# A change to a kernel

A Trainium2 kernel in raw Bass. Each change is traced through the code before it is run; then its result is given, and at the end why.

## The inputs

From the reference program:

~~~python
D_MODEL = 1024
BATCH = 1
SEQ = 256
DEPTH = 1
ATTN_GROUPS = ((128, 1), (512, 4), (2048, 16))
N_ATTN_GROUPS = len(ATTN_GROUPS)
ATTN_HEADS = 8
ATTN_HEAD_DIM = D_MODEL // 16
ATTN_GROUP_WIDTH = ATTN_HEADS * ATTN_HEAD_DIM
ATTN_QKV_WIDTH = N_ATTN_GROUPS * ATTN_GROUP_WIDTH
RET_HEADS = 4
RET_KEY_DIM = D_MODEL // 8
RET_VALUE_DIM = 2 * RET_KEY_DIM
RET_QK_WIDTH = RET_HEADS * RET_KEY_DIM
RET_V_WIDTH = RET_HEADS * RET_VALUE_DIM
RET_CHUNK = 128
N_BRANCHES = 2
IN_SPLITS = (ATTN_QKV_WIDTH, ATTN_QKV_WIDTH, ATTN_QKV_WIDTH,
             RET_QK_WIDTH, RET_QK_WIDTH, RET_V_WIDTH, RET_V_WIDTH,
             D_MODEL, D_MODEL)
IN_WIDTH = sum(IN_SPLITS)
N_EXPERT_GROUPS = 4
EXPERTS_PER_GROUP = 8
N_EXPERTS = N_EXPERT_GROUPS * EXPERTS_PER_GROUP
TOP_K_IN_GROUP = 2
EXPERT_FF = D_MODEL // 2
EPS = 1e-6
kernel_name = "hybrid_dilated_attn_retention_hmoe_block"
_drawn_inputs = setup_inputs
def setup_inputs(seed: int = 0) -> dict:
    key = jax.random.key(seed)
    ks = jax.random.split(key, 16)
    f32 = jnp.float32
    nrm = lambda k, shape, fan_in: jax.random.normal(k, shape, f32) * (fan_in ** -0.5)
    gain = lambda k, shape: 1.0 + 0.01 * jax.random.normal(k, shape, f32)
    return {
        "x": jax.random.normal(ks[0], (BATCH, SEQ, D_MODEL), f32),
        "g_mix": gain(ks[1], (DEPTH, D_MODEL)),
        "w_in": nrm(ks[2], (DEPTH, D_MODEL, IN_WIDTH), D_MODEL),
        "w_attn_branch": nrm(ks[3], (DEPTH, ATTN_GROUP_WIDTH, D_MODEL), ATTN_GROUP_WIDTH),
        "w_ret_branch": nrm(ks[4], (DEPTH, RET_V_WIDTH, D_MODEL), RET_V_WIDTH),
        "w_out": nrm(ks[5], (DEPTH, D_MODEL, D_MODEL), D_MODEL),
        "g_ffn": gain(ks[6], (DEPTH, D_MODEL)),
        "w_group_router": nrm(ks[7], (DEPTH, D_MODEL, N_EXPERT_GROUPS), D_MODEL),
        "b_group_router": 0.01 * jax.random.normal(ks[8], (DEPTH, N_EXPERT_GROUPS), f32),
        "w_expert_router": nrm(ks[9], (DEPTH, D_MODEL, N_EXPERTS), D_MODEL),
        "b_expert_router": 0.01 * jax.random.normal(ks[10], (DEPTH, N_EXPERTS), f32),
        "w_gate": nrm(ks[11], (DEPTH, N_EXPERTS, D_MODEL, EXPERT_FF), D_MODEL),
        "w_up": nrm(ks[12], (DEPTH, N_EXPERTS, D_MODEL, EXPERT_FF), D_MODEL),
        "w_down": nrm(ks[13], (DEPTH, N_EXPERTS, EXPERT_FF, D_MODEL), EXPERT_FF),
        "g_final": gain(ks[14], (D_MODEL,)),
    }
def setup_inputs(seed=0):
    import zlib
    import numpy as np
    out = dict(_drawn_inputs(seed))
    spreads = {}
    factors = {'b_group_router': 3.907, 'b_expert_router': 8.0, 'g_final': 33.124, 'g_ffn': 3.133}
    for name, (base, spread) in spreads.items():
        noise = np.random.default_rng([zlib.crc32(name.encode()), seed]).standard_normal(out[name].shape)
        drawn = base * np.exp(spread * noise) if base else spread * noise
        out[name] = __import__('jax').numpy.asarray(drawn.astype(out[name].dtype))
    for name, factor in factors.items():
        out[name] = (out[name] * factor).astype(out[name].dtype)
    return out
~~~

## The kernel

This version passes the check below. Parts that the changes do not touch are left out, as marked.

~~~python
from contextlib import ExitStack
import numpy as np
import concourse.bass as bass
from concourse import mybir
ALU = mybir.AluOpType
ACT = mybir.ActivationFunctionType
AX_X = mybir.AxisListType.X
F32 = mybir.dt.float32
F32R = mybir.dt.float32r
I32 = mybir.dt.int32
U32 = mybir.dt.uint32
BF16 = mybir.dt.bfloat16
P = 128
# ... lines 14 to 17 left out
N_GROUPS = 4
PER_GROUP = 8
EPS = 1e-6
SLOTS = 32
TEAM = 4
MASKED = -1e30
D3_PIECES = ((0, 2), (2, 3), (3, 4))
def chain(eng, sem, base):
    count = [0]
    def link(ins):
        count[0] += 1
        ins.then_inc(sem, 1)
        eng.wait_ge(sem, base + count[0])
    return link, count
def hybrid_block(nc, x, g_mix, w_in, w_attn, w_ret, w_out, g_ffn, w_router, b_router,
                 w_gate, w_up, w_down, g_final, out):
    T, D = x.shape
    TT = T // P
    KT = D // P
# ... lines 37 to 40 left out
    E, _, FF = w_gate.shape
    FT = FF // P
    NP = E // TEAM
    PAIRS = HEADS // 2
    NR = N_GROUPS + E
# ... lines 46 to 70 left out
    with ExitStack() as ctx:
        def sb(name, shape, dt=F32):
            return ctx.enter_context(nc.sbuf_tensor(name, shape, dt))
        def sem(name):
            return ctx.enter_context(nc.semaphore(name))
        ps = ctx.enter_context(nc.psum_tensor("ps", [P, 8, 512], F32))
# ... lines 77 to 87 left out
        hn = sb("hn", [P, TT, KT, P])
# ... lines 89 to 93 left out
        ident = sb("ident", [P, P])
        before = sb("before", [P, P], BF16)
        ones = sb("ones", [P, P], BF16)
        ident_b = sb("ident_b", [NP, NP], BF16)
        expert_ids = sb("expert_ids", [P, E])
        gain_k = sb("gain_k", [P, KT])
        mix_k = sb("mix_k", [P, KT])
        gain_s = sb("gain_s", [P, KT])
# ... lines 102 to 107 left out
        rev_ids = sb("rev_ids", [P, NR])
# ... lines 109 to 137 left out
        normed = hn[:, :, :, :].rearrange("p a k q -> p (a k q)").rearrange("p (k t) -> p k t", k=KT)
# ... lines 139 to 149 left out
        h2T = take(KT * T).rearrange("p (k t) -> p k t", k=KT)
        take = carve([0])
        xg = take(KT * P).rearrange("p (k s) -> p k s", k=KT)
# ... lines 153 to 158 left out
        onehot = take(TT * P).rearrange("p (a s) -> p a s", a=TT)
# ... lines 160 to 171 left out
        wr = sb("wr", [P, KT, NR])
        br = sb("br", [P, NR])
        lg = sb("lg", [P, TT, NR])
        ra = sb("ra", [P, TT, NR])
        rb = sb("rb", [P, TT, NR])
        r1 = sb("r1", [P, 12, TT])
        top = sb("top", [P, TT, 8])
        top_at = sb("top_at", [P, TT, 8], U32)
# ... lines 180 to 185 stand in the diff
        fuller = sb("fuller", [NP, 1])
        begun = sb("begun", [NP, ROUNDS])
        rounds = sb("rounds", [NP, 1], BF16)
        sched = sb("sched", [1, 2, NP], I32)
        order = sb("order", [1, 2, PASSES], I32)
        last_pass = sb("last_pass", [1, 1], I32)
        started = decay[0:1, 0:2, :].rearrange("p a (n q) -> p (a n) q", q=NP)
# ... lines 193 to 198 stand in the diff
        s_wr = sem("s_wr")
        s_gk = sem("s_gk")
        s_mix = sem("s_mix")
        dist_done, dil_done, bias_done = sem("dist_done"), sem("dil_done"), sem("bias_done")
        ones_done, spread_done, roots_psum, roots_ev, normed_done = (sem("ones_done"), sem("spread_done"), sem("roots_psum"),
# ... lines 204 to 217 left out
        const_ready = sem("const_ready")
# ... lines 219 to 223 left out
        hn_done = sem("hn_done")
        hT_psum = sem("hT_psum")
        hT_act = sem("hT_act")
        hT_dve = sem("hT_dve")
# ... lines 228 to 241 left out
        roT_done, roT_hi, roT_lo = sem("roT_done"), sem("roT_hi"), sem("roT_lo")
        g_ready = sem("g_ready")
        bA_done, bR_done, bA_ev, b_tmp, b_sum = (sem("bA_done"), sem("bR_done"), sem("bA_ev"),
                                                 sem("b_tmp"), sem("b_sum"))
        b_hi, b_ready = sem("b_hi"), sem("b_ready")
# ... lines 247 to 252 stand in the diff
        gather_lo, gather_hi = sem("gather_lo"), sem("gather_hi")
        xg_ev = sem("xg_ev")
        gate_half, up_half = sem("gate_half"), sem("up_half")
        gate_done, up_done, silu_done, hid_ready = sem("gate_done"), sem("up_done"), sem("silu_done"), sem("hid_ready")
        hidT_done, hidT_ev = sem("hidT_done"), sem("hidT_ev")
        pgt_done, pgt_ev = sem("pgt_done"), sem("pgt_ev")
# ... lines 259 to 274 left out
        def parts(s, n, steps, in_place=False):
            both = (high_part[:, s, 0:n], low_part[:, s, 0:n]) if in_place else (split[:, s, 0, 0:n], split[:, s, 1, 0:n])
            return [one.rearrange("p (k n) -> p k n", k=steps) for one in both]
# ... lines 278 to 284 left out
        def final_pass(eng):
            return eng.value_load(last_pass[0:1, 0:1], min_val=NP - 1, max_val=PASSES - 1)
        def bank(b, n=512):
            return ps[:, b, 0:n]
        def banks(b, n=1024):
            return ps[:, b:b + 2, :].rearrange("p b n -> p (b n)")[:, 0:n]
        def s_cols(u):
            return (banks(4, UC[0]), banks(2, UC[0]), bank(6, UC[1]), bank(7, UC[1]))[u]
        block = ctx.enter_context(nc.Block())
        @block.sync
        def _(sp):
# ... lines 296 to 359 left out
            def load_last_down(p, done):
                for m, (f, end) in enumerate(D3_PIECES):
                    sp.wait_ge(up_done if m else up_half, done)
# ... lines 363 to 370 left out
            def refill(p, q, n, first=False):
                if first:
                    for h, done in enumerate((gate_half, gate_done)):
                        sp.wait_ge(done, 1)
# ... lines 375 to 419 left out
        def _(pool):
            link, _n = chain(pool, pool_chain, 0)
            link(pool.memset(ident[:, :], 0.0))
            pool.affine_select(out=ident[:, :], in_=ident[:, :], compare_op=ALU.not_equal, fill=1.0, base=0,
                               pattern=[[-1, P]], channel_multiplier=1).then_inc(const_ready, 1)
            pool.memset(half_neg[:, :], -0.5).then_inc(const_ready, 1)
# ... lines 426 to 430 left out
            pool.iota(dist_i[:, :], pattern=[[1, T]], base=-P, channel_multiplier=-1).then_inc(const_ready, 1)
# ... lines 432 to 438 left out
            pool.affine_select(out=before[:, :], in_=before[:, :], compare_op=ALU.is_gt, fill=0.0, base=0,
                               pattern=[[1, P]], channel_multiplier=-1).then_inc(const_ready, 1)
            pool.memset(ones[:, :], 1.0).then_inc(const_ready, 1)
            pool.iota(slot_ids[:, :], pattern=[[1, ROUNDS * SLOTS]], base=1, channel_multiplier=0,
                      allow_small_or_imprecise_dtypes=True).then_inc(const_ready, 1)
            pool.iota(rev_ids[:, :], pattern=[[-1, NR]], base=NR, channel_multiplier=0,
                      allow_small_or_imprecise_dtypes=True).then_inc(const_ready, 1)
            pool.iota(expert_ids[:, :], pattern=[[1, E]], base=0, channel_multiplier=0,
                      allow_small_or_imprecise_dtypes=True).then_inc(const_ready, 1)
            link(pool.memset(ident_b[:, :], 0.0))
            pool.affine_select(out=ident_b[:, :], in_=ident_b[:, :], compare_op=ALU.not_equal, fill=1.0, base=0,
                               pattern=[[-1, NP]], channel_multiplier=1).then_inc(const_ready, 1)
            pool.wait_ge(const_ready, 2)
# ... lines 452 to 471 left out
        def _(act):
# ... lines 473 to 484 left out
            def normed_high(m):
                act.wait_ge(normed_done, 2 * m + 2)
                act.activation(hT[:, 0, 2 * m:2 * m + 2, :], normed[:, 2 * m:2 * m + 2, :], ACT.Copy).then_inc(hT_act, 1)
            high(0, 0, W_A)
            act.wait_ge(roots_psum, 1)
            act.activation(roots, bank(4, T), ACT.Copy).then_inc(roots_ev, 1)
# ... lines 491 to 494 left out
            def attention(i, n_next):
# ... lines 496 to 514 left out
                act.activation(oAT[:, 0, at, :].rearrange("p a t -> p (a t)"), bank(4, T), ACT.Copy).then_inc(aoT_hi, 1)
# ... lines 516 to 526 left out
            for i in range(TWOS):
# ... lines 528 to 531 left out
                if i > 0:
                    turned_high(i - 1)
                    act.dma_start(wr[:, :, :], w_router.rearrange("(k p) n -> p k n", p=P)).then_inc(s_wr, 16)
                    act.dma_start(br[:, :], b_router.partition_broadcast(P)).then_inc(s_wr, 16)
                else:
                    act.dma_start(gain_k[:, :], g_ffn.rearrange("(k p) -> p k", p=P),
                                  allow_slow_non_contiguous=True).then_inc(s_gk, 16)
                    act.dma_start(gain_s[:, :], g_ffn.rearrange("(p k) -> p k", k=KT)).then_inc(s_gk, 16)
# ... lines 540 to 548 left out
            for q in range(GI):
# ... lines 550 to 552 left out
                for a, dst in ((0, gateA), (1, gateR)):
                    act.activation(dst[:, 2 * q:2 * q + 2, :].rearrange("p c t -> p (c t)"), bank(2 * (q % 2) + a),
# ... lines 555 to 560 left out
            for u, (a, e) in enumerate(MERGED):
                high(Q_OUT + u // CH, u % CH, W_B)
                act.wait_ge(b_sum, u + 1)
                act.activation(merged_hi[:, a:e, :], merged[:, a:e, :], ACT.Copy).then_inc(b_hi, 1)
            for s in range(1, CH):
                high(Q_OUT + 1, s, W_B)
            def square_rows(t):
                act.wait_ge(sq_done, TT + t)
                act.wait_ge(x2_ev, 2 * t + 2)
# ... lines 570 to 578 stand in the diff
                act.wait_ge(rstd_done, TT + t + 1)
                act.activation(hn[:, t, :, :], x2[:, t, :].rearrange("q (p k) -> q k p", k=KT), ACT.Copy,
                               scale=rstd[:, 1, t:t + 1]).then_inc(hn_done, 1)
            for t in range(TT):
                act.wait_ge(d_route, 1)
                act.activation(ra[:, t, 0:N_GROUPS], ra[:, t, 0:N_GROUPS], ACT.Exp,
                               accum_out=r1[:, 2, t:t + 1]).then_inc(gexp, 1)
            act.wait_ge(d_route, 2)
            act.activation(r1[:, 6, :], r1[:, 5, :], ACT.Exp).then_inc(e2exp, 1)
            def one_pass(n):
                act.wait_ge(gate_done, n + 1)
                act.activation(sg, bank(2), ACT.Silu).then_inc(silu_done, 1)
                act.wait_ge(hidT_done, n + 1)
                act.activation(hidT.rearrange("p f s -> p (f s)"), bank(0), ACT.Copy).then_inc(hidT_ev, 1)
                for h in range(2):
                    act.wait_ge(down_done[h], n + 1)
                    act.activation(yS[:, h * HALF:(h + 1) * HALF], bank(2 + h), ACT.Copy).then_inc(yS_ev[h], 1)
# ... lines 596 to 599 left out
            def square_half(h, t):
                ins = act.activation(junk[:, h * HALF:(h + 1) * HALF], bank(4 + 2 * t + h), ACT.Square,
# ... lines 602 to 615 left out
            for h in range(2):
                cols = slice(h * HALF, (h + 1) * HALF)
# ... lines 618 to 620 left out
        def _(dve):
            link, _n = chain(dve, dve_chain, 0)
            def low(Q, s, n):
                dve.wait_ge(hi_ready, CH * Q + s + 1)
                if is_in_place(Q):
                    dve.tensor_tensor(low_part[:, s, 0:n], raw(s, n), high_part[:, s, 0:n].bitcast(F32),
                                      ALU.subtract).then_inc(lo_ready, 1)
                else:
                    dve.tensor_tensor(split[:, s, 1, 0:n], raw(s, n), split[:, s, 0, 0:n].bitcast(F32),
                                      ALU.subtract).then_inc(lo_ready, 1)
# ... lines 631 to 636 left out
            dve.wait_ge(const_ready, 3)
            dve.wait_ge(dist_done, 1)
            for g in range(1, NG):
                link(dve.tensor_single_scalar(resid_i, dist_i, GROUPS[g][1] - 1, ALU.bitwise_and))
                link(dve.tensor_copy(resid_f, resid_i))
                dve.scalar_tensor_tensor(bias_t[:, g, :], resid_f, MASKED, dist, ALU.mult, ALU.add).then_inc(dil_done, 1)
                dve.wait_ge(dil_done, g)
            for t in range(TT):
                dve.wait_ge(sq_done, t + 1)
                dve.tensor_scalar(ms[:, 0, t:t + 1], ss[:, 0, t:t + 1], 1.0 / D, EPS, ALU.mult, ALU.add).then_inc(ms_done, 1)
                dve.wait_ge(rstd_done, t + 1)
                dve.tensor_scalar(spread[:, t, :], ident[:, :], rstd[:, 0, t:t + 1], None, ALU.mult).then_inc(spread_done, 1)
# ... lines 649 to 651 left out
            def norm_columns(m):
                dve.wait_ge(hT_psum, 3 if m < 2 else 4)
                for k in (2 * m, 2 * m + 1):
                    dve.scalar_tensor_tensor(normed[:, k, :], ps[:, k // 2, (k % 2) * T:(k % 2 + 1) * T], mix_k[:, k:k + 1],
                                             roots, ALU.mult, ALU.mult).then_inc(normed_done, 1)
            def normed_low(m):
                dve.wait_ge(hT_act, m + 1)
                dve.tensor_tensor(hT[:, 1, 2 * m:2 * m + 2, :], normed[:, 2 * m:2 * m + 2, :],
                                  hT[:, 0, 2 * m:2 * m + 2, :].bitcast(F32), ALU.subtract).then_inc(hT_dve, 1)
# ... lines 661 to 672 left out
            def attention(i, n_next):
# ... lines 674 to 680 left out
                def normalise(u):
                    dve.wait_ge(ap_ready, 4 * i + u + 1)
                    dve.reciprocal(rden[:, u:u + 1], den[:, u:u + 1]).then_inc(ap_rden, 1)
                    dve.wait_ge(ap_rden, 4 * i + u + 1)
                    dve.tensor_scalar(probs[u], probs[u], rden[:, u:u + 1], None, ALU.mult).then_inc(ap_norm, 1)
                for u in range(4):
                    span = T if u < 2 else P
                    dve.wait_ge(as_done, 4 * i + u + 1)
                    dve.scalar_tensor_tensor(probs[u].rearrange("p (g s) -> p g s", g=NG),
                                             bias_t[:, :, T - span:T], slope[:, u % 2:u % 2 + 1],
                                             s_cols(u).rearrange("p (g s) -> p g s", g=NG),
                                             ALU.mult, ALU.add).then_inc(as_chain, 1)
# ... lines 693 to 698 left out
                dve.tensor_scalar(slope[:, :], slope[:, :], 2.0 ** (-16.0 / HEADS), None, ALU.mult).then_inc(slope_chain, 1)
# ... lines 700 to 708 left out
                dve.tensor_tensor(oAT[:, 1, at, :].rearrange("p a t -> p (a t)"), bank(4, T),
                                  oAT[:, 0, at, :].bitcast(F32).rearrange("p a t -> p (a t)"),
                                  ALU.subtract).then_inc(aoT_lo, 1)
# ... lines 712 to 715 left out
            def turned_low(i):
                dve.wait_ge(roT_hi, i + 1)
                tiles = slice(4 * i, 4 * i + 4)
                dve.tensor_tensor(oRT[:, 1, tiles, :].rearrange("p a t -> p (a t)"), banks(4),
                                  oRT[:, 0, tiles, :].bitcast(F32).rearrange("p a t -> p (a t)"),
                                  ALU.subtract).then_inc(roT_lo, 1)
            for i in range(TWOS):
# ... lines 723 to 731 left out
                for j in range(2):
                    dve.wait_ge(rat_done, 2 * i + j + 1)
                    for c, n in ((0, T), (T, P)):
                        ins = dve.scalar_tensor_tensor(attR[j][:, c:c + n], ps[:, j, c:c + n], float(RK) ** -0.5,
# ... lines 736 to 748 left out
                dve.tensor_scalar(meanvar[:, :, 1], meanvar[:, :, 1], EPS, None, ALU.add).then_inc(rvar, 1)
# ... lines 750 to 759 left out
                dve.tensor_tensor(oR, oR, swish, ALU.mult).then_inc(r_out, 1)
                low(Q_RET + 3 + 3 * i, 3, n_next)
            for q in range(GI):
                for s in range(CH):
                    low(Q_GATE + 1 + q, s, W_G if q < GI - 1 else W_B)
                if q == 0:
# ... lines 766 to 768 left out
                    dve.tensor_tensor(wr[:, :, :], wr[:, :, :], gain_k[:, :].unsqueeze(2).to_broadcast([P, KT, NR]),
                                      ALU.mult).then_inc(wr_ready, 1)
# ... lines 771 to 773 left out
            for b in range(KT // 2):
# ... lines 775 to 778 left out
                dve.tensor_tensor(merged[:, 2 * b:2 * b + 2, :], ps[:, 4 + b, :].rearrange("p (c t) -> p c t", c=2),
                                  gateA[:, 2 * b:2 * b + 2, :], ALU.mult).then_inc(bA_ev, 1)
# ... lines 781 to 784 left out
            def weigh_branch(u):
# ... lines 786 to 791 left out
                dve.tensor_tensor(gateR[:, tiles, :], ps[:, 0:KT // 2, :].rearrange("p b (c t) -> p (b c) t", c=2)[:, tiles, :],
                                  gateR[:, tiles, :], ALU.mult).then_inc(b_tmp, 1)
            def add_branch(u):
                tiles = slice(*MERGED[u])
                dve.wait_ge(b_tmp, u + 1)
                dve.tensor_tensor(merged[:, tiles, :], merged[:, tiles, :], gateR[:, tiles, :], ALU.add).then_inc(b_sum, 1)
            def merged_low(u):
                tiles = slice(*MERGED[u])
                dve.wait_ge(b_hi, u + 1)
                dve.tensor_tensor(merged_lo[:, tiles, :], merged[:, tiles, :], merged_hi[:, tiles, :].bitcast(F32),
                                  ALU.subtract).then_inc(b_ready, 1)
# ... lines 803 to 823 left out
            for t in range(TT):
                for h in range(2):
                    if 2 * t + h < 3:
                        dve.wait_ge(proj_done, 2 * t + h + 1)
                    else:
# ... lines 829 to 879 stand in the diff
            def place_tokens(p, at):
                for t in range(TT):
                    dve.tensor_tensor(onehot[:, t, :].rearrange("p (j s) -> p j s", j=TEAM),
                                      slot_ids[:, bass.ds(at, SLOTS)].unsqueeze(1).to_broadcast([P, TEAM, SLOTS]),
                                      each(pos, t, p), ALU.is_equal).then_inc(P_built, 1)
            def weigh_tokens(p, n):
                dve.wait_ge(P_built, TT * n + TT)
                for t in range(TT):
# ... lines 888 to 899 stand in the diff
                dve.tensor_tensor(hid, sg, bank(3), ALU.mult).then_inc(hid_ready, 1)
# ... lines 901 to 925 stand in the diff
            dve.scalar_tensor_tensor(last_pass[:, :], ps[0:1, 3, NP - 1:NP], -1.0, sched[:, 1, NP - 1:NP],
                                     ALU.add, ALU.add).then_inc(sched_ready, 1)
            begins = sched[:, 1, :].unsqueeze(1).to_broadcast([1, PASSES, NP])
# ... lines 929 to 940 stand in the diff
            with dve.Fori(1, final_pass(dve) + 1) as n:
                p = dve.value_load(order[0:1, 0, bass.ds(n, 1)], min_val=0, max_val=NP - 1)
# ... lines 943 to 949 stand in the diff
                dve.tensor_tensor(res[:, t, cols], bank(4 + 2 * t + h), gain[:, cols], ALU.mult).then_inc(weighed[t], 1)
            dve.wait_ge(s_gain, 16)
            for t in range(TT):
                dve.wait_ge(sq_half, t + 1)
                weigh(0, t)
                dve.tensor_scalar(ms[:, 3, t:t + 1], ss[:, 3, t:t + 1], 1.0 / D, EPS, ALU.mult, ALU.add).then_inc(ms_half, 1)
            for t in range(TT):
                dve.wait_ge(ms_half, t + 1)
                dve.wait_ge(sq_done, 2 * TT + t + 1)
                dve.scalar_tensor_tensor(ms[:, 2, t:t + 1], ss[:, 2, t:t + 1], 1.0 / D, ms[:, 3, t:t + 1],
                                         ALU.mult, ALU.add).then_inc(ms_done, 1)
                weigh(1, t)
            dve.wait_ge(rstd_done, 2 * TT + 2)
            for h in range(2):
                cols = slice(h * HALF, (h + 1) * HALF)
                dve.wait_ge(weighed[1], h + 1)
                dve.tensor_scalar(res[:, 1, cols], res[:, 1, cols], rstd[:, 2, 1:2], None, ALU.mult).then_inc(fin[1], 1)
        @block.tensor
        def _(pe):
            def mm(o, l, r, start, stop, shared=False):
                return pe.matmul(o, lhsT=l, rhs=r, start=start, stop=stop, skip_group_check=shared)
            def mm3(o, l, r, start):
                mm(o, l[0], r[0], start, False, True)
                mm(o, l[0], r[1], False, False, True)
                return mm(o, l[1], r[0], False, False, True)
            def unread(n):
                for _i in range(n):
                    mm(ps[:, 7, 0:P], ident[:, :], ident[:, :], True, True)
            def transpose_rows(t):
                pe.wait_ge(s_x[t], 16)
                rows_t = xs[:, t, :].rearrange("q (p k) -> q k p", k=KT)
                for k in range(KT):
                    at = (k % 2) * T + t * P
                    ins = pe.transpose(ps[:, k // 2, at:at + P], rows_t[:, k, :], ident[:, :])
                    if k in (3, 7):
                        ins.then_inc(hT_psum, 1)
            def quad(Q, n, steps, use, chunks=range(CH), in_place=False):
                for s in chunks:
                    pe.wait_ge(lo_ready, CH * Q + s + 1)
                    ins = use(s, parts(s, n, steps, in_place))
# ... lines 990 to 1009 left out
            pe.wait_ge(const_ready, 1)
# ... lines 1011 to 1022 left out
            with pe.Fori(0, PAIRS) as i:
                queries = columns(NG, 0, W_A)
                for s in range(CH):
                    pe.wait_ge(hT_dve, s + 1)
# ... lines 1027 to 1075 left out
            for i in range(TWOS):
# ... lines 1077 to 1081 left out
                for j in range(2):
                    mm(ps[:, j, 0:T], qkR[:, 2 + j, 0:P], qkR[:, j, :], True, True)
                    mm(ps[:, j, T:T + P], qkR[:, 2 + j, P:T], qkR[:, j, P:T], True, True).then_inc(rat_done, 1)
# ... lines 1085 to 1088 left out
                for j in range(2):
                    v0, v1 = (vR[:, t, j * RV:(j + 1) * RV] for t in range(TT))
                    mm(ps[:, 2 + j, 0:RV], attR[j][:, 0:P], v0, True, True)
                    mm(ps[:, 2 + j, RV:2 * RV], attR[j][:, P:2 * P], v0, True, False)
                    mm(ps[:, 2 + j, RV:2 * RV], attR[j][:, 2 * P:3 * P], v1, False, True).then_inc(ry_done, 1)
# ... lines 1094 to 1101 left out
            def branch(outs_from, c0, tile_of, oT, n_c, done):
                def use(s, w):
                    c = c0 + s
                    for j in range(KT):
# ... lines 1106 to 1108 left out
                        if c == n_c - 1 and j % 2 == 1 and j < KT - 1:
                            ins.then_inc(done, 1)
# ... lines 1111 to 1120 left out
            def project_out(j0):
                def use(s, w):
                    j = j0 + s
                    pe.wait_ge(b_ready, sum(a <= j for a, _e in MERGED))
                    for t in range(TT):
                        for h in range(2):
                            tokens = slice(t * P, (t + 1) * P)
                            ins = mm3(ps[:, 4 + 2 * t + h, :], [merged_hi[:, j, tokens], merged_lo[:, j, tokens]],
                                      [w[a][:, 0, h * HALF:(h + 1) * HALF] for a in range(2)], j == 0)
                            if j == KT - 1 and 2 * t + h < 3:
                                ins.then_inc(proj_done, 1)
                    return ins
# ... lines 1133 to 1162 stand in the diff
                ins = mm(ps[0:NP, 2, j:j + 1], chosen[:, j, :], ones[:, 0:1], True, True)
            ins.then_inc(cnt_done, 1)
            def scatter(h, t):
                return mm(ps[:, 4 + 2 * t + h, :], gatedT[:, t * P:(t + 1) * P], yS[:, h * HALF:(h + 1) * HALF],
                          False, False, True)
            def team(b, w, steps, left, cols, n_steps):
                for k in steps:
                    for j in range(TEAM):
                        rows_j = slice(j * SLOTS, (j + 1) * SLOTS)
                        ins = mm(ps[rows_j, b, :], left[:, k, rows_j], w[j][:, k, cols], k == 0, k == n_steps - 1)
                return ins
# ... lines 1174 to 1195 stand in the diff
                    scatter(0, 0)
                pe.wait_ge(xg_ev, 2 * n + 2)
# ... lines 1198 to 1203 stand in the diff
                    pe.wait_ge(yS_ev[1], n)
                    scatter(0, 1)
                    scatter(1, 0)
                    scatter(1, 1)
                pe.wait_ge(up_loaded, 64 * n + 64)
                for h, done in enumerate((up_half, up_done)):
                    team(3, w_up, range(4 * h, 4 * h + 4), xg, slice(0, FF), KT).then_inc(done, 1)
                pe.wait_ge(Pg_built, TT * n + TT)
                for t in range(TT):
                    ins = pe.transpose(ps[:, 1, t * P:(t + 1) * P], gated[:, t, :], ident[:, :])
                ins.then_inc(pgt_done, 1)
                pe.wait_ge(hid_ready, n + 1)
                for f in range(FT):
                    ins = pe.transpose(ps[:, 0, f * P:(f + 1) * P], hid[:, f:FF:FT], ident[:, :])
# ... lines 1218 to 1221 left out
                for f in range(FT):
                    for m, (at, _end) in enumerate(D3_PIECES):
# ... lines 1224 to 1227 left out
                    for h in range(2):
                        if last and f == FT - 1:
                            if h == 1:
                                pe.wait_ge(pgt_ev, n + 1)
# ... lines 1232 to 1234 left out
                        ins = team(2 + h, w_down_last if last else w_down, range(f, f + 1), hidT,
                                   slice(h * HALF, (h + 1) * HALF), FT)
                        if f == FT - 1:
                            ins.then_inc(down_done[h], 1)
            one_pass(0, first=True)
# ... lines 1240 to 1275 left out
~~~

## The check

Each version is built for the chip and then run in the instruction-level simulator with its race detector on. The run must end, and the outputs must be finite and agree with the reference within bounds. A version can fail by a data race, a semaphore race, a deadlock, NaN or inf, wrong values, a read of memory that it has not written, or a refusal by the build. The simulator fills memory that was never written with NaN and refuses most reads of bytes that still belong to an earlier tile.

## Change 1, to the kernel above

~~~diff
--- before.py
+++ after.py
@@ -180,6 +180,7 @@
         oh1 = sb("oh1", [P, TT, E])
         oh2 = sb("oh2", [P, TT, E])
         gate = sb("gate", [P, TT, E])
+        choice = sb("choice", [P, 2, TT, E], BF16)
         sel = sb("sel", [P, TT, E], BF16)
         sel_all = sb("sel_all", [P, E], BF16)
         pos = sb("pos", [P, TT, E])
@@ -193,6 +194,7 @@
         order_f = decay[0:1, 2, 0:PASSES]
         begin_f = decay[0:1, 2, PASSES:2 * PASSES]
         gatedT = sb("gatedT", [P, T])
+        logitsT = gatedT[:, 0:P]
         res = hn[:, :, :, :].rearrange("p a k q -> p a (k q)")
         s_x = [sem(f"s_x{t}") for t in range(TT)]
         s_gain = sem("s_gain")
@@ -247,6 +249,7 @@
         logits_done, gexp, e2exp = sem("logits_done"), sem("gexp"), sem("e2exp")
         d_route = sem("d_route")
         weighted = sem("weighted")
+        logitsT_done, logitsT_ev, choice_ready = sem("logitsT_done"), sem("logitsT_ev"), sem("choice_ready")
         sel_ready, pos_done, sched_ready = sem("sel_ready"), sem("pos_done"), sem("sched_ready")
         cnt_done, rounds_ready, sched_psum = sem("cnt_done"), sem("rounds_ready"), sem("sched_psum")
         P_built, Pg_built = sem("P_built"), sem("Pg_built")
@@ -570,9 +573,9 @@
                 act.activation(hn[:, t, :, :].rearrange("p k q -> p (k q)"), x2[:, t, :], ACT.Square,
                                accum_out=ss[:, 1, t:t + 1]).then_inc(sq_done, 1)
             square_rows(0)
-            for t in range(TT):
-                act.wait_ge(hT_psum, 2 * TT + 2 * t + 2)
-                act.activation(h2T[:, 4:8, t * P:(t + 1) * P], ps[:, 2 * t + 1, :].rearrange("p (k t) -> p k t", k=4),
+            for h in range(2):
+                act.wait_ge(hT_psum, 2 * TT + 2 * h + 2)
+                act.activation(h2T[:, 4 * h:4 * h + 4, P:2 * P], ps[:, 2 + h, :].rearrange("p (k t) -> p k t", k=4),
                                ACT.Copy).then_inc(hT_act, 1)
             square_rows(1)
             for t in range(TT):
@@ -829,51 +832,53 @@
                         dve.wait_ge(chunk_used, CH * QUADS)
                     cols = slice(h * HALF, (h + 1) * HALF)
                     dve.tensor_tensor(x2[:, t, cols], bank(4 + 2 * t + h), xs[:, t, cols], ALU.add).then_inc(x2_ev, 1)
-            for t in range(TT):
-                dve.wait_ge(hT_psum, 2 * TT + 2 * t + 1)
-                dve.tensor_copy(h2T[:, 0:4, t * P:(t + 1) * P],
-                                ps[:, 2 * t, :].rearrange("p (k t) -> p k t", k=4)).then_inc(hT_dve, 1)
+            for h in range(2):
+                dve.wait_ge(hT_psum, 2 * TT + 2 * h + 1)
+                dve.tensor_copy(h2T[:, 4 * h:4 * h + 4, 0:P],
+                                ps[:, h, :].rearrange("p (k t) -> p k t", k=4)).then_inc(hT_dve, 1)
             for t in range(TT):
                 dve.wait_ge(sq_done, TT + t + 1)
                 dve.tensor_scalar(ms[:, 1, t:t + 1], ss[:, 1, t:t + 1], 1.0 / D, EPS, ALU.mult,
                                   ALU.add).then_inc(ms_done, 1)
+            dve.wait_ge(const_ready, 9)
+            ids = rev_ids[:, 0:N_GROUPS]
+            link(dve.tensor_scalar(ids, ids, -MASKED, None, ALU.mult))
+            dve.wait_ge(logitsT_done, 1)
+            dve.tensor_copy(logitsT, ps[:, 0, 0:P]).then_inc(logitsT_ev, 1)
             dve.wait_ge(rstd_done, 2 * TT)
             dve.wait_ge(logits_done, 1)
-            dve.wait_ge(const_ready, 9)
             def per_row(k, n):
                 return r1[:, k, :].unsqueeze(2).to_broadcast([P, TT, n])
-            lp = ps[:, 0, 0:TT * 64].rearrange("p (a n) -> p a n", a=TT)[:, :, 0:NR]
+            lp = ps[:, 1, 0:TT * 64].rearrange("p (a n) -> p a n", a=TT)[:, :, 0:NR]
             dve.scalar_tensor_tensor(lg[:, 0, :], lp[:, 0, :], rstd[:, 1, 0:1], br[:, :], ALU.mult, ALU.add)
             link(dve.scalar_tensor_tensor(lg[:, 1, :], lp[:, 1, :], rstd[:, 1, 1:2], br[:, :], ALU.mult, ALU.add))
             gl, el = lg[:, :, 0:N_GROUPS], lg[:, :, N_GROUPS:NR]
             rga, rgb = ra[:, :, 0:N_GROUPS], rb[:, :, 0:N_GROUPS]
-            ids = rev_ids[:, 0:N_GROUPS].unsqueeze(1).to_broadcast([P, TT, N_GROUPS])
             link(dve.tensor_reduce(r1[:, 0, :], gl, AX_X, ALU.max))
-            link(dve.tensor_tensor(rgb, gl, per_row(0, N_GROUPS), ALU.is_equal))
-            link(dve.tensor_tensor(rgb, rgb, ids, ALU.mult))
+            for t in range(TT):
+                ins = dve.scalar_tensor_tensor(rgb[:, t, :], gl[:, t, :], r1[:, 0, t:t + 1], ids, ALU.is_equal, ALU.mult)
+            link(ins)
             link(dve.tensor_reduce(r1[:, 1, :], rgb, AX_X, ALU.max))
-            link(dve.tensor_tensor(rgb, rgb, per_row(1, N_GROUPS), ALU.not_equal))
             for t in range(TT):
                 el_g = lg[:, t, N_GROUPS:NR].rearrange("p (g n) -> p g n", g=N_GROUPS)
-                ins = dve.scalar_tensor_tensor(el_g, rgb[:, t, :].unsqueeze(2).to_broadcast([P, N_GROUPS, PER_GROUP]), MASKED,
-                                               el_g, ALU.mult, ALU.add)
+                ins = dve.scalar_tensor_tensor(el_g, rgb[:, t, :].unsqueeze(2).to_broadcast([P, N_GROUPS, PER_GROUP]),
+                                               r1[:, 1, t:t + 1], el_g, ALU.subtract, ALU.add)
             link(ins)
             dve.max(top[:, 0, :], lg[:, 0, N_GROUPS:NR])
             link(dve.max(top[:, 1, :], lg[:, 1, N_GROUPS:NR]))
             dve.max_index(top_at[:, 0, :], top[:, 0, :], lg[:, 0, N_GROUPS:NR])
             link(dve.max_index(top_at[:, 1, :], top[:, 1, :], lg[:, 1, N_GROUPS:NR]))
-            for place, oh in ((0, oh1), (1, oh2)):
-                ins = dve.tensor_tensor(oh[:, :, :], expert_ids[:, :].unsqueeze(1).to_broadcast([P, TT, E]),
-                                        top_at[:, :, place:place + 1].to_broadcast([P, TT, E]), ALU.is_equal)
-            link(ins)
-            dve.tensor_tensor(sel[:, :, :], oh1[:, :, :], oh2[:, :, :], ALU.add).then_inc(sel_ready, 1)
-            dve.tensor_tensor(rga, gl, per_row(0, N_GROUPS), ALU.subtract).then_inc(d_route, 1)
-            dve.tensor_tensor(r1[:, 5, :], top[:, :, 1], top[:, :, 0], ALU.subtract).then_inc(d_route, 1)
+            for place in range(2):
+                dve.tensor_tensor(choice[:, place, :, :], expert_ids[:, :].unsqueeze(1).to_broadcast([P, TT, E]),
+                                  top_at[:, :, place:place + 1].to_broadcast([P, TT, E]),
+                                  ALU.is_equal).then_inc(choice_ready, 1)
+            dve.wait_ge(choice_ready, 2)
+            dve.tensor_tensor(sel[:, :, :], choice[:, 0, :, :], choice[:, 1, :, :], ALU.add).then_inc(sel_ready, 1)
             dve.wait_ge(sel_ready, 1)
-            dve.tensor_tensor(sel_all[:, :], sel[:, 0, :], sel[:, 1, :], ALU.add).then_inc(sel_ready, 1)
             dve.wait_ge(pos_done, 1)
             pp = ps[:, 1, 0:TT * E].rearrange("p (a n) -> p a n", a=TT)
             dve.scalar_tensor_tensor(pos[:, :, :], pp, 1.0, sel[:, :, :], ALU.add, ALU.mult).then_inc(weighted, 1)
+            dve.tensor_tensor(sel_all[:, :], sel[:, 0, :], sel[:, 1, :], ALU.add).then_inc(sel_ready, 1)
             dve.wait_ge(weighted, 1)
             def each(table, t, p):
                 return table[:, t, bass.ds(TEAM * p, TEAM)].unsqueeze(2).to_broadcast([P, TEAM, SLOTS])
@@ -888,12 +893,11 @@
                     dve.tensor_tensor(gated[:, t, :].rearrange("p (j s) -> p j s", j=TEAM),
                                       onehot[:, t, :].rearrange("p (j s) -> p j s", j=TEAM), each(gate, t, p),
                                       ALU.mult).then_inc(Pg_built, 1)
-            def evict_gather(n):
-                for h, done in enumerate((gather_lo, gather_hi)):
-                    dve.wait_ge(done, n + 1)
-                    steps = slice(4 * h, 4 * h + 4)
-                    dve.tensor_tensor(xg[:, steps, :], bank(h).rearrange("p (k s) -> p k s", k=4),
-                                      gain_s[:, steps].unsqueeze(2).to_broadcast([P, 4, P]), ALU.mult).then_inc(xg_ev, 1)
+            def evict_gather(n, h, done):
+                dve.wait_ge(done, n + 1)
+                steps = slice(4 * h, 4 * h + 4)
+                dve.tensor_tensor(xg[:, steps, :], bank(h).rearrange("p (k s) -> p k s", k=4),
+                                  gain_s[:, steps].unsqueeze(2).to_broadcast([P, 4, P]), ALU.mult).then_inc(xg_ev, 1)
             def finish_pass(n):
                 dve.wait_ge(silu_done, n + 1)
                 dve.wait_ge(up_done, n + 1)
@@ -901,25 +905,15 @@
                 dve.wait_ge(pgt_done, n + 1)
                 dve.tensor_copy(gatedT[:, :], bank(1, T)).then_inc(pgt_ev, 1)
             place_tokens(0, 0)
+            dve.tensor_tensor(rga, gl, per_row(0, N_GROUPS), ALU.subtract).then_inc(d_route, 1)
+            dve.tensor_tensor(r1[:, 5, :], top[:, :, 1], top[:, :, 0], ALU.subtract).then_inc(d_route, 1)
             dve.wait_ge(cnt_done, 1)
             link(dve.tensor_reduce(fuller[:, :], ps[0:NP, 2, 0:TEAM], AX_X, ALU.max))
             link(dve.tensor_scalar(fuller[:, :], fuller[:, :], 1.0, None, ALU.max))
             link(dve.tensor_scalar(begun[:, :], slot_ids[0:NP, 0:ROUNDS * SLOTS:SLOTS], fuller[:, 0:1], None, ALU.is_le))
             link(dve.tensor_reduce(fuller[:, :], begun[:, :], AX_X, ALU.add))
             dve.tensor_copy(rounds[:, :], fuller[:, :]).then_inc(rounds_ready, 1)
-            dve.wait_ge(gexp, TT)
-            dve.wait_ge(e2exp, 1)
-            link(dve.tensor_scalar(r1[:, 9, :], r1[:, 6, :], 1.0, None, ALU.add))
-            link(dve.tensor_tensor(r1[:, 9, :], r1[:, 9, :], r1[:, 2, :], ALU.mult))
-            link(dve.reciprocal(r1[:, 10, :], r1[:, 9, :]))
-            dve.tensor_tensor(oh1[:, :, :], oh1[:, :, :], per_row(10, E), ALU.mult).then_inc(weighted, 1)
-            link(dve.tensor_tensor(r1[:, 11, :], r1[:, 10, :], r1[:, 6, :], ALU.mult))
-            link(dve.tensor_tensor(oh2[:, :, :], oh2[:, :, :], per_row(11, E), ALU.mult))
-            dve.wait_ge(weighted, 2)
-            dve.tensor_tensor(gate[:, :, :], oh1[:, :, :], oh2[:, :, :], ALU.add).then_inc(weighted, 1)
-            evict_gather(0)
-            dve.wait_ge(weighted, 3)
-            weigh_tokens(0, 0)
+            evict_gather(0, 0, gather_lo)
             dve.wait_ge(sched_psum, 1)
             dve.tensor_copy(sched[:, :, :].rearrange("p a n -> p (a n)"), ps[0:1, 3, 0:2 * NP]).then_inc(sched_ready, 1)
             dve.wait_ge(sched_ready, 1)
@@ -929,12 +923,25 @@
             order_link, _n = chain(dve, order_chain, 0)
             order_link(dve.tensor_tensor(started, slot_ids[0:1, 0:PASSES].unsqueeze(2).to_broadcast([1, PASSES, NP]),
                                          begins, ALU.is_gt))
+            evict_gather(0, 1, gather_hi)
             order_link(dve.tensor_reduce(order_f, started, AX_X, ALU.add))
             dve.tensor_scalar(order[:, 0, :], order_f, -1.0, None, ALU.add).then_inc(order_ready, 1)
             order_link(dve.tensor_tensor(started, started, begins, ALU.mult))
             order_link(dve.tensor_reduce(begin_f, started, AX_X, ALU.max))
             order_link(dve.scalar_tensor_tensor(begin_f, slot_ids[0:1, 0:PASSES], -1.0, begin_f, ALU.add, ALU.subtract))
             dve.tensor_scalar(order[:, 1, :], begin_f, float(SLOTS), None, ALU.mult).then_inc(order_ready, 1)
+            dve.wait_ge(gexp, TT)
+            dve.wait_ge(e2exp, 1)
+            link(dve.tensor_scalar(r1[:, 9, :], r1[:, 6, :], 1.0, None, ALU.add))
+            link(dve.tensor_tensor(r1[:, 9, :], r1[:, 9, :], r1[:, 2, :], ALU.mult))
+            link(dve.reciprocal(r1[:, 10, :], r1[:, 9, :]))
+            dve.tensor_tensor(oh1[:, :, :], choice[:, 0, :, :], per_row(10, E), ALU.mult).then_inc(weighted, 1)
+            link(dve.tensor_tensor(r1[:, 11, :], r1[:, 10, :], r1[:, 6, :], ALU.mult))
+            link(dve.tensor_tensor(oh2[:, :, :], choice[:, 1, :, :], per_row(11, E), ALU.mult))
+            dve.wait_ge(weighted, 2)
+            dve.tensor_tensor(gate[:, :, :], oh1[:, :, :], oh2[:, :, :], ALU.add).then_inc(weighted, 1)
+            dve.wait_ge(weighted, 3)
+            weigh_tokens(0, 0)
             finish_pass(0)
             dve.wait_ge(order_ready, 2)
             dve.wait_ge(sched_ready, 2)
@@ -943,7 +950,8 @@
                 at = dve.value_load(order[0:1, 1, bass.ds(n, 1)], min_val=0, max_val=(ROUNDS - 1) * SLOTS)
                 place_tokens(p, at)
                 weigh_tokens(p, n)
-                evict_gather(n)
+                evict_gather(n, 0, gather_lo)
+                evict_gather(n, 1, gather_hi)
                 finish_pass(n)
             def weigh(h, t):
                 cols = slice(h * HALF, (h + 1) * HALF)
@@ -1133,30 +1141,37 @@
                 return use
             quad(Q_OUT, W_B, 1, project_out(0), in_place=True)
             quad(Q_OUT + 1, W_B, 1, project_out(CH), in_place=True)
-            for t in range(TT):
-                for h in range(2):
+            for h in range(2):
+                for t in range(TT):
                     pe.wait_ge(x2_ev, 2 * t + h + 1)
                     for k in range(4):
                         at = h * HALF + k * P
                         ins = pe.transpose(ps[:, 2 * t + h, k * P:(k + 1) * P], x2[:, t, at:at + P], ident[:, :])
                     ins.then_inc(hT_psum, 1)
             pe.wait_ge(wr_ready, 1)
-            for t in range(TT):
-                pe.wait_ge(hT_dve, 2 * TT + t + 1)
-                pe.wait_ge(hT_act, 2 * TT + t + 1)
-                for k in range(KT):
-                    ins = mm(ps[:, 0, t * 64:t * 64 + NR], h2T[:, k, t * P:(t + 1) * P], wr[:, k, :], k == 0, k == KT - 1)
+            for k in range(KT):
+                if k % 4 == 0:
+                    pe.wait_ge(hT_dve, 2 * TT + k // 4 + 1)
+                    pe.wait_ge(hT_act, 2 * TT + k // 4 + 1)
+                for t in range(TT):
+                    ins = mm(ps[t * 64:t * 64 + NR, 0, 0:P], wr[:, k, :], h2T[:, k, t * P:(t + 1) * P], k == 0, k == KT - 1)
+            ins.then_inc(logitsT_done, 1)
+            pe.wait_ge(logitsT_ev, 1)
+            for t in range(TT):
+                rows_t = slice(t * 64, t * 64 + NR)
+                ins = pe.transpose(ps[:, 1, t * 64:t * 64 + NR], logitsT[rows_t, :], ident[rows_t, rows_t])
             ins.then_inc(logits_done, 1)
             def begin_sum(t, h):
                 mm(ps[:, 4 + 2 * t + h, :], ident[:, :], x2[:, t, h * HALF:(h + 1) * HALF], True, False, True)
             begin_sum(0, 0)
             begin_sum(0, 1)
-            begin_sum(1, 0)
             pe.wait_ge(const_ready, 9)
-            pe.wait_ge(sel_ready, 1)
-            mm(ps[:, 1, 0:E], before[:, :], sel[:, 0, :], True, True)
-            mm(ps[:, 1, E:2 * E], ones[:, :], sel[:, 0, :], True, False)
-            mm(ps[:, 1, E:2 * E], before[:, :], sel[:, 1, :], False, True).then_inc(pos_done, 1)
+            for place in range(2):
+                pe.wait_ge(choice_ready, place + 1)
+                mm(ps[:, 1, 0:E], before[:, :], choice[:, place, 0, :], place == 0, False, True)
+                mm(ps[:, 1, E:2 * E], ones[:, :], choice[:, place, 0, :], False, False, True)
+                ins = mm(ps[:, 1, E:2 * E], before[:, :], choice[:, place, 1, :], False, place == 1, True)
+            ins.then_inc(pos_done, 1)
             pe.wait_ge(sel_ready, 2)
             chosen = sel_all[:, :].rearrange("p (n j) -> p j n", j=TEAM)
             for j in range(TEAM):
@@ -1174,22 +1189,23 @@
             w_gate, w_up = ([slots[a].rearrange("p (k n) -> p k n", k=KT) for a in at] for at in (G_AT, U_AT))
             w_down, w_down_last = ([slots[a].rearrange("p (c n) -> p c n", c=FT) for a in at] for at in (D_AT, D_LAST))
             def one_pass(n, first=False, last=False):
-                pe.wait_ge(P_built, TT * n + TT)
+                if not first:
+                    pe.wait_ge(P_built, TT * n + TT)
+                    pe.wait_ge(pgt_ev, n)
+                for h, done in enumerate((gather_lo, gather_hi)):
+                    for t in range(TT):
+                        if first and h == 0:
+                            pe.wait_ge(P_built, t + 1)
+                            pe.wait_ge(hn_done, t + 1)
+                        for k in range(4):
+                            ins = mm(ps[:, h, k * P:(k + 1) * P], hn[:, t, 4 * h + k, :], onehot[:, t, :],
+                                     t == 0 and k == 0, t == TT - 1 and k == 3, True)
+                    ins.then_inc(done, 1)
+                    if first and h == 0:
+                        pe.wait_ge(rounds_ready, 1)
+                        mm(ps[0:1, 3, 0:NP], rounds[:, :], ident_b[:, :], True, True)
+                        mm(ps[0:1, 3, NP:2 * NP], rounds[:, :], before[0:NP, 0:NP], True, True).then_inc(sched_psum, 1)
                 if first:
-                    pe.wait_ge(hn_done, TT)
-                else:
-                    pe.wait_ge(pgt_ev, n)
-                for k in range(KT):
-                    for t in range(TT):
-                        ins = mm(ps[:, k // 4, (k % 4) * P:(k % 4 + 1) * P], hn[:, t, k, :], onehot[:, t, :],
-                                 t == 0, t == TT - 1)
-                    if k in (3, 7):
-                        ins.then_inc(gather_lo if k == 3 else gather_hi, 1)
-                if first:
-                    begin_sum(1, 1)
-                    pe.wait_ge(rounds_ready, 1)
-                    mm(ps[0:1, 3, 0:NP], rounds[:, :], ident_b[:, :], True, True)
-                    mm(ps[0:1, 3, NP:2 * NP], rounds[:, :], before[0:NP, 0:NP], True, True).then_inc(sched_psum, 1)
                     pe.wait_ge(early, 16 * (TEAM * PAIRS + GI + 4 + CH))
                 else:
                     pe.wait_ge(yS_ev[0], n)
@@ -1198,6 +1214,9 @@
                 pe.wait_ge(gate_loaded, 64 if first else 64 * n + 128)
                 for h, done in enumerate((gate_half, gate_done)):
                     team(2, w_gate, range(4 * h, 4 * h + 4), xg, slice(0, FF), KT).then_inc(done, 1)
+                    if first and h == 0:
+                        begin_sum(1, 0)
+                        begin_sum(1, 1)
                 if first:
                     pe.wait_ge(sched_ready, 2)
                 else:
~~~

### Trace

1. The hunks, in order.
- New bf16 `choice` [128, 2, 2, 32].
- `logitsT = gatedT[:, 0:P]`, 128 partitions by 128 fp32.
- New semaphores `logitsT_done`, `logitsT_ev`, `choice_ready`.
- ScalarE evicts banks 2 and 3 into `h2T[:, 4h:4h+4, P:2P]`.
- VectorE evicts banks 0 and 1 into `h2T[..., 0:P]`, scales `ids`, copies bank 0 into `logitsT`, reads `lp` from bank 1, fuses the group mask, writes `choice`, moves `sel_all` later.
- `evict_gather` takes one half per call.
- The `d_route` producers move after `place_tokens(0, 0)`; the gate block moves later.
- `evict_gather(0, 1, gather_hi)` and the gate block enter the order chain.
- The loop calls both halves.
- TensorE: transposes in h-outer order, router matmuls into `ps[t*64:t*64+NR, 0, 0:P]`, transposes back into bank 1, position matmuls from `choice`.
- Gather matmuls regrouped per bank; the schedule matmuls move between halves.
- `begin_sum(1, 0)` and `begin_sum(1, 1)` move into the gate phase.

2. Constants. `N_EXPERTS` is 32, so E = 32, NR = 4 + 32 = 36, TT = 256/128 = 2, KT = 8, NP = 8.

3. Transposes and `hT_psum`. The count stands at 4 after `transpose_rows` (two increments per t). The new order (h0,t0), (h0,t1), (h1,t0), (h1,t1) fills banks 0, 2, 1, 3 and gives counts 5, 6, 7, 8. VectorE h=0 waits 5 and reads bank 0; h=1 waits 7 and reads bank 1. ScalarE h=0 waits 6 and reads bank 2; h=1 waits 8 and reads bank 3. Each bank holds token tile t, k-steps 4h to 4h+3, which matches the destination slices. The two readers never share a bank. `x2_ev` waits are 1, 3, 2, 4, all produced before VectorE reaches its `hT_psum` wait, so no cycle forms.

4. Router matmuls against the bank 0 reader. At k=0 TensorE waits `hT_dve` ≥ 5 and `hT_act` ≥ 5: the bank 0 copy is complete and both token halves of k-steps 0 to 3 are in `h2T`. At k=4 it waits 6 and 6. VectorE's read of bank 1 may overlap writes to bank 0, a different bank. Ordered.

5. Two groups open in bank 0. The t=0 output covers partitions 0 to 35 (quadrants 0 and 1), the t=1 output partitions 64 to 99 (quadrants 2 and 3). The Trainium skill, page "PSUM — Partial Sum Buffer", states that `first_mm` clears bits only on the quadrants the matmul writes and that groups in different quadrants of one bank are independent. The t=1 start therefore leaves the t=0 bits alone. Start partition 64 is a legal column tile. `mm` is called without `shared`; what the group check does with interleaved groups on disjoint quadrants the Trainium skill does not say.

6. The copy into `logitsT`. The line is `dve.tensor_copy(logitsT, ps[:, 0, 0:P])` after `logitsT_done` ≥ 1. It reads all 128 partitions, while the router matmuls wrote only 0 to 35 and 64 to 99. Are 36 to 63 and 100 to 127 unwritten? The transpose at h=0, t=0, k=0 wrote `ps[:, 0, 0:P]` on every partition under the same tensor `ps`, and clearing bits leaves data in place. Those partitions hold finite stale values, and the later transposes read only `rows_t`. `gatedT` is its own allocation, rewritten in `finish_pass(0)` after `pgt_done`, which TensorE raises long after these transposes. Closed.

7. Transposes back into bank 1. After `pe.wait_ge(logitsT_ev, 1)` the loop issues two instructions with no wait between them:
- t=0: input `logitsT[0:36, :]`, identity `ident[0:36, 0:36]`, output `ps[:, 1, 0:36]`.
- t=1: input `logitsT[64:100, :]`, identity `ident[64:100, 64:100]`, output `ps[:, 1, 64:100]`.

The operands of t=0 start at SBUF partition 0 and those of t=1 at partition 64. The Trainium skill, page "TensorE: Matmul & The Clock Gate", says the row position of a tile follows the start partition of the SBUF operands and that matmuls in distinct row groups run concurrently. With K = 36 the first occupies row groups 0 and 1, the second row groups 2 and 3: different row tiles. Both outputs cover partitions 0 to 127 of bank 1, so all four quadrants are shared.

8. Does anything separate them? Only the last carries `then_inc(logits_done, 1)`; no semaphore lies between the two. Disjoint columns do not help: the Trainium skill, page "PSUM — Partial Sum Buffer", states that different row tiles may not access one bank at the same time, that software must synchronise them, and that such a pair in one bank and quadrant raised the collision error at four or more fp32 columns. Here each writes 36. Program order makes them start and finish in order but lets them overlap. This is a bank conflict, present in the instruction stream on every schedule.

9. Bank 1, later users. The earlier VectorE read of bank 1 is covered by `hT_dve` ≥ 6. `lp` is read after `logits_done`, and its `link` precedes the `choice` writes, so the position matmuls (waiting `choice_ready` ≥ 1) follow that read. Only the first position matmul has start set; columns 32 to 63 find their bits clear, since the last transposes set only 0 to 35 and 64 to 99 and the start clears the bank, so the `ones` matmul overwrites and the rest add. The sum over both places equals the old sum over `sel`.

10. Group mask. `ids` becomes 36e30, 35e30, 34e30, 33e30, finite in fp32. For the chosen group `rgb - r1[1]` is exactly 0; elsewhere it is at most about −1e30. The scaled slice `rev_ids[:, 0:4]` has no other printed reader; lines left out may hold one. The write follows `const_ready` ≥ 9 and is linked.

11. Gathers. First pass, bank 0: start only at t=0, k=0, four disjoint column blocks, t=1 adds. Bank 1 gathers follow `P_built` ≥ 2, which follows `weighted` ≥ 1, the end of the `pp` read. TensorE waits `rounds_ready` between halves; VectorE raises it after `cnt_done`, which needs `sel_ready` ≥ 2, raised before `place_tokens`. `gather_lo` precedes `sched_psum`, and `gather_hi` follows it, matching VectorE's wait order. No cycle appears. `sel_all` reads `sel` after `sel_ready` ≥ 1.

12. Moved gate block. `gexp` and `e2exp` depend on `d_route`, raised earlier in VectorE's stream. `weighted` still counts 1, 2, 3, with the wait for 2 placed before the third increment. `begin_sum(1, ·)` writes banks 6 and 7 before any scatter, their last VectorE reads being covered by `x2_ev` ≥ 4.

13. Weighing. The semaphore counts, flags and values trace clean. The one fault found is the pair of transposes of steps 7 and 8, from row tiles at partitions 0 and 64 into bank 1 with no wait. An objection of the group check to the interleaved groups of step 5 would come earlier but rests on unknown behaviour. The forecast is a PSUM bank conflict reported as a data race at the second transpose; should the detector not model row-tile overlap, the version would likely pass.

Verdict before the run: it fails with a data race (chance of passing: 30 in 100).

### Result

The version failed with a data race.

~~~text
PsumBankConflict: PSUM bank conflict (core 0): PE WRITE(ps) and the earlier PE WRITE(ps) both use PSUM bank 1, partitions 0-31, and nothing orders them: the earlier instruction is PE instruction #2225 and engine PE is only synchronized with PE instructions through #2224. PSUM collision: two Tensor Engine matmuls from different row tiles (stationary operands at SBUF partitions 0 and 64, tiling mode 64x128) write the same PSUM bank quadrant (partitions 0-127 and 0-127) without ordering. The PE array runs different row tiles of one tiling mode concurrently; on trn2 this is NRT error 1004 (PSUM_COLLISION) at 4 or more fp32 columns per matmul and silently wrong sums at 1-2 columns.
Prior Instruction I-3748 :  PE Matmult wait:S[logitsT_ev]>=1 out=[dt.float32@ps_set+512:[[4096, 128], [1, 36]]] in=[dt.float32@ident_set:[[128, 36], [1, 36]], dt.float32@gatedT_set:[[256, 36], [1, 128]]] start_tensor_calc=True stop_tensor_calc=True is_transpose=True tile_size=(64, 128) tile_position=(0, 0) 
Current Instruction I-3749 :  PE Matmult out=[dt.float32@ps_set+576:[[4096, 128], [1, 36]]] in=[dt.float32@ident_set+8256:[[128, 36], [1, 36]], dt.float32@gatedT_set+16384:[[256, 36], [1, 128]]] start_tensor_calc=True stop_tensor_calc=True is_transpose=True tile_size=(64, 128) tile_position=(64, 0)  update:S[logits_done]++1
~~~

## Trying a fix

Steps 7 and 8 found this. The message's I-3748 (`tile_position=(0, 0)`) and I-3749 (`(64, 0)`) are the two `logitsT` transposes, both in bank 1. They need a completed-write wait between them; TensorE can wait on `logits_done`, with VectorE then waiting for both increments.

~~~diff
--- before.py
+++ after.py
@@ -847,5 +847,5 @@
             dve.tensor_copy(logitsT, ps[:, 0, 0:P]).then_inc(logitsT_ev, 1)
             dve.wait_ge(rstd_done, 2 * TT)
-            dve.wait_ge(logits_done, 1)
+            dve.wait_ge(logits_done, TT)
             def per_row(k, n):
                 return r1[:, k, :].unsqueeze(2).to_broadcast([P, TT, n])
@@ -1160,6 +1160,6 @@
             for t in range(TT):
                 rows_t = slice(t * 64, t * 64 + NR)
-                ins = pe.transpose(ps[:, 1, t * 64:t * 64 + NR], logitsT[rows_t, :], ident[rows_t, rows_t])
-            ins.then_inc(logits_done, 1)
+                pe.transpose(ps[:, 1, t * 64:t * 64 + NR], logitsT[rows_t, :], ident[rows_t, rows_t]).then_inc(logits_done, 1)
+                pe.wait_ge(logits_done, t + 1)
             def begin_sum(t, h):
                 mm(ps[:, 4 + 2 * t + h, :], ident[:, :], x2[:, t, h * HALF:(h + 1) * HALF], True, False, True)
~~~

The second transpose starts only after the first has completed, so the two row tiles no longer write bank 1 together. VectorE waits for 2, which covers both column blocks. The second increment is ordered after the wait for 1, so it causes no semaphore race. The main remaining risks are a left-out use of `logits_done` and a later fault in the interleaved groups or moved gathers that the first report hid. Chance of passing: 80 in 100.

The patched version passed the check.

The run confirms that ordering the two transposes clears the report and that no hidden second fault fails the check; the patched version was not run on a chip. The patch cures the fault. It gives up the overlap of the two transposes, and its wait at t=1, which the fault does not call for, also holds `begin_sum` back. A wait is not the only cure: separate banks, with `lp` changed to match, would also do.

## Why change 1 failed

The deciding rule comes from the Trainium skill, page "PSUM — Partial Sum Buffer": different row tiles must not write one bank and quadrant at once, whatever the columns, and software has to order them. The page reports an error on trn2 at this width, so the hazard is real on a chip too. Before the change the router matmuls wrote the logits straight into PSUM with operands on all 128 partitions, so the logits involved no second row tile.

The trace in hindsight. Steps 7 and 8 decided it. Step 9's conclusion holds: the start flag on the first position matmul clears the bits of bank 1, columns 32 to 63 included. Its other reason, "the last transposes set only 0 to 35 and 64 to 99", is not needed and is loose: columns 32 to 35 lie inside 0 to 35, and both transposes carry `start_tensor_calc=True`, so the second also clears the bits that the first set. Step 1 puts the gate block in the order chain; the diff places it after the chain's last instruction, which changes nothing in the outcome. Step 5's doubt about the group check is settled: the patched version keeps the interleaved groups and passes. Step 13's doubt is settled: the detector models row tiles. Step 3's base count of `hT_psum`, step 4's of `hT_dve` and `hT_act`, and step 10's readers of `rev_ids` rest partly on left-out lines.

To carry over. When two TensorE transposes or matmuls with no wait between them lie in different row tiles, as with SBUF operands that start at partitions 0 and 64, check whether the outputs share a PSUM bank and quadrant. If they do and the two are in one tiling mode, disjoint columns and program order do not protect them; a completion wait, separate banks, one row tile for both or a single instruction removes the conflict.
